# A change to a kernel

A Trainium2 kernel in raw Bass. Each change is traced through the code before it is run; then its result is given, and at the end why.

## The inputs

From the reference program:

~~~python
D_MODEL = 1024
BATCH = 1
SEQ = 256
DEPTH = 1
CTX_LEN = 256
GRID_W = 64
GDN_HEADS = 8
GDN_DK = 64
GDN_DV = 64
SSD_HEADS = 8
SSD_HEADDIM = 64
SSD_GROUPS = 2
SSD_STATE = 128
CONV_W = 5
CHUNK = 64
N_EXPERTS = 32
TOP_K = 4
D_EXPERT = 1024
SWIGLU_LIMIT = 7.0
SWIGLU_ALPHA = 1.702
MOE_BLOCK = 256
EPS = 1e-6
GDN_QK = GDN_HEADS * GDN_DK
GDN_V = GDN_HEADS * GDN_DV
GDN_CONV_CH = 2 * GDN_QK + GDN_V
GDN_COLS = GDN_CONV_CH + GDN_V + 4 * GDN_HEADS
SSD_INNER = SSD_HEADS * SSD_HEADDIM
SSD_BC = SSD_GROUPS * SSD_STATE
SSD_CONV_CH = SSD_INNER + 2 * SSD_BC
SSD_COLS = SSD_CONV_CH + SSD_INNER + 2 * SSD_HEADS
IN_COLS = GDN_COLS + SSD_COLS
D_MIX = GDN_V + SSD_INNER
kernel_name = "hybrid_gdn_ssd_moe_diffusion_layer"
~~~

The reference program's inputs, by name, type and shape:

~~~text
x: float32 [1, 256, 1024]
c: float32 [1, 1024]
ctx: float32 [1, 256, 1024]
c_ctx: float32 [1024]
w_ada: float32 [1, 1024, 6144]
b_ada: float32 [1, 6144]
norm_pre_mix: float32 [1, 1024]
norm_post_mix: float32 [1, 1024]
norm_pre_ffn: float32 [1, 1024]
norm_post_ffn: float32 [1, 1024]
w_in: float32 [1, 1024, 3632]
gdn_conv_w: float32 [1, 5, 1536]
gdn_A_log: float32 [1, 2, 8]
gdn_dt_bias: float32 [1, 2, 8]
gdn_norm_w: float32 [1, 64]
ssd_conv_w: float32 [1, 5, 1024]
ssd_conv_b: float32 [1, 1024]
ssd_A_log: float32 [1, 2, 8]
ssd_dt_bias: float32 [1, 2, 8]
ssd_D: float32 [1, 8]
ssd_norm_w: float32 [1, 512]
w_out: float32 [1, 1024, 1024]
w_router: float32 [1, 1024, 32]
b_router: float32 [1, 32]
w_gate: float32 [1, 32, 1024, 1024]
b_gate: float32 [1, 32, 1024]
w_up: float32 [1, 32, 1024, 1024]
b_up: float32 [1, 32, 1024]
w_down: float32 [1, 32, 1024, 1024]
b_down: float32 [1, 32, 1024]
~~~

## The kernel

This version passes the check below. Parts that the changes do not touch are left out, as marked.

~~~python
from contextlib import ExitStack
import concourse.bass as bass
from concourse import mybir
F32 = mybir.dt.float32
BF16 = mybir.dt.bfloat16
I32 = mybir.dt.int32
ALU = mybir.AluOpType
ACT = mybir.ActivationFunctionType
AX = mybir.AxisListType
P = 128
D = 1024
KT = D // P
CTX = SEQ = 256
ROWS, GRID_W = 4, 64
# ... lines 15 to 17 left out
EPS = 1e-6
# ... lines 19 to 25 left out
ARENA = 53100
LEVELS = (2, 4, 8, 16, 32)
PIECES = 6
FM = ([("k", i, True) for i in range(4)] + [("q", i, False) for i in range(4)]
# ... lines 30 to 35 left out
    if FM[_i][0] in ("v", "xs", "b"):
        TURNED.append(_i)
    if NKQ + 2 <= _i < NKQ + 6:
        TURNED.append(_i - NKQ - 2)
ADA_AT = 11
# ... lines 41 to 47 stand in the diff
                    ("eye96", 32), ("k16", 16)):
        CONSTS[name] = (at, n)
        at += n
    return at
NCONST = _const_layout()
NFIRST = CONSTS["tri"][0]
class Book:
    def __init__(self, old=None):
        self.old = old.new if old else {}
        self.per_old = old.per if old else {}
        self.new, self.per, self.dry = {}, {}, old is None
class Lane:
    def __init__(self, sems, book, name):
        self.sems, self.book, self.name = sems, book, name
        self.sem, self.n, self.turn, self.per = None, 0, None, 1
    def stage(self, name):
        self.sem_name = f"{self.name}_{name}"
        self.sem, self.n, self.turn = self.sems(self.sem_name), 0, None
    def mark(self, *step):
        self.n += 1
        if step:
            key = (self.name,) + step
            assert self.book.new.get(key, (self.sem_name,))[0] == self.sem_name, step
            self.book.new[key] = (self.sem_name, self.n)
        return self.sem, 1
    def own(self):
        return self.sem, self.n if self.turn is None else self.turn * self.per + self.n
    def at(self, who, *step, back=0):
        name, value = self.book.old.get((who,) + step) or self.book.new.get((who,) + step) or (f"{who}_dry", 1)
        assert self.book.dry or (who,) + step in self.book.old, (who, step)
        if name in self.book.per_old:
            value = (self.turn - back) * self.book.per_old[name] + value
        return self.sems(name), value
    def open_loop(self):
        self.per = self.book.per_old.get(self.sem_name, 1)
# ... lines 83 to 85 left out
    def end_turn(self):
        self.book.per[self.sem_name] = self.n
def view(ap, *dims):
    names = "abcdef"[:len(dims)]
    if len(dims) == 1:
        return ap
    return ap.rearrange(f"p ({' '.join(names)}) -> p {' '.join(names)}",
                        **{n: d for n, d in zip(names[:-1], dims[:-1])})
def lay_out_sbuf():
    at = {}
    def put(base, *items):
        for name, n in items:
            assert name not in at
            at[name] = (base, n)
# ... lines 100 to 106 stand in the diff
    put(ops, ("xmT", KT * 768), ("modp", 4 * 512), ("modq", 512), ("ada", 2 * 4096), ("win", 3 * 1024),
        ("xh", D), ("pad", 2 * 520), ("conv", 2 * 512), ("nrm", 6 * 512), ("sc", 256), ("wsm", 384))
    g = put(ops, ("MT", 2 * 2048), ("attnT", 2048))
    assert g == at["modp"][0]
    g = put(g, ("DT", 4 * 512), ("X0", 1024), ("XT0", 1024), ("Q", 1024), ("XTf", 2048),
            ("Xn", 512), ("Tn", 512), ("kdS", 4096), ("US", 4096), ("WT", 2048), ("keG", 4 * 512))
    free = CONSTS["qmask"][0]
    free = put(free, ("Z21", 128), ("T1", 128), ("own", 96), ("mX", 64), ("mQ", 64), ("negc", 128), ("tric", 128))
    assert free <= CONSTS["qmask"][0] + 256 * LEVELS.index(16)
    put(at["x"][0], ("tmp", 1024), ("Ysym", 512), ("Z8", 256), ("Y8", 256))
    put(at["Xn"][0], ("O", 1024))
    put(at["WT"][0], ("yt", 4 * 512), ("mixT", KT * 256))
    put(at["kdS"][0], ("wout", KT * D))
    e = put(keep, ("h", 2 * D), ("hp", 3 * D), ("wr", 256), ("bias", 3 * 512), ("acc", 2 * D), ("hid", 6 * 512))
    assert at["wr"][0] >= at["k_tm"][0] and at["bias"][0] + at["bias"][1] <= at["xs_tm"][0]
    put(at["hid"][0], ("mix", 2 * D))
    put(e, ("hT", KT * 256))
    e = put(e, ("xcT", 512), ("hidT", 512), ("y", 512), ("GT", 256), ("Sg", 256))
    put(e, ("Sb", 64), ("route", 1500), ("ring", PIECES * 4096))
    return at
AT = lay_out_sbuf()
def layer_program(nc, book, x, ctx, consts, cc, b_ada, w_ada, wfm, wz, wsm, cols, small, wrow, w_out, w_router,
                  w_gate, w_up, w_down, b_gate, b_up, b_down, out):
    stack = ExitStack()
    with stack:
        arena = stack.enter_context(nc.sbuf_tensor("arena", [P, ARENA], F32))
        intab = stack.enter_context(nc.sbuf_tensor("intab", [1, 96], I32))
        ps = [stack.enter_context(nc.psum_tensor(f"bank{i}", [P, 512], F32))[:, :] for i in range(8)]
        known = {}
        def sems(name):
            if name not in known:
                known[name] = stack.enter_context(nc.semaphore(name))
            return known[name]
        def area(name, lo=0, n=None):
            base, size = AT[name]
            n = size - lo if n is None else n
            assert lo + n <= size, name
            return arena[:, base + lo:base + lo + n]
        def const(name, lo=0, n=None):
            base, size = CONSTS[name]
            return area("const", base + lo, size - lo if n is None else n)
        ident = const("ident")
        tri = view(const("tri"), 2, 128)
        neg = view(const("neg"), 2, 128)
        qmask = view(const("qmask"), 5, 2, 128)
        m1t = view(const("m1t"), 2, 128)
        xin = view(area("x"), 2, D)
        rows = view(area("rows"), 4, D)
# ... lines 155 to 160 stand in the diff
        kT = view(area("kT"), 4, 512)
        qT = view(area("qT"), 4, 256)
        bT = view(area("bT"), 2, 512)
        cT = view(area("cT"), 2, 256)
        k_tm, v_tm, xs_tm = (view(area(n), 4, 512) for n in ("k_tm", "v_tm", "xs_tm"))
        b_tm = view(area("b_tm"), 4, 256)
        zs = view(area("z"), 4, 512)
        ctx_in = view(area("k_tm"), 2, D)
        xmT = view(area("xmT"), KT, 768)
        modp, modq = area("modp"), area("modq")
# ... lines 171 to 184 stand in the diff
        def gates(*dims):
            n = 1
            for d in dims:
                n *= d
# ... lines 189 to 191 left out
        modc = gates(16, 2)
        a1 = gates(8, 2)
        ssq = gates(16)
        newt = gates(4, 16)
# ... lines 196 to 201 left out
        Gc, gl, eG, ekd, egl = (gates(4, 32) for _ in range(5))
# ... lines 203 to 225 left out
        S, Sx, Se = view(area("MT", 0, 2048), 4, 512), area("XT0", 0, 512), view(area("X0"), 2, 512)
# ... lines 227 to 245 left out
        bias = area("bias").bitcast(BF16).rearrange("p (m d) -> p m d", m=3)
# ... lines 247 to 292 left out
        def lane(name):
            return Lane(sems, book, name)
        def barrier(eng, me, name):
            for other in ("pe", "act", "dve", "pool", "sp"):
# ... lines 297 to 303 left out
        def _(sp):
            L = lane("sp")
            ready = {}
            def load(name, dst, src):
                n = ready[name] = ready.get(name, 0) + 1
                sp.dma_start(dst, src).then_inc(sems(f"in_{name}"), 16)
# ... lines 310 to 330 stand in the diff
            for i in range(3):
                load(f"win{i}", area("win", i * 1024, 1024), wfm[i])
            load("wrow", area("rows", 0, 3 * D), wrow)
            def load_brow(which):
                load(f"brow{which}", brow[which], b_ada[:, D * (which + 2):D * (which + 3)].broadcast_to([P, D]))
            sp.wait_ge(*L.at("dve", "xh", 3))
            for which in range(3):
                load_brow(which)
            for i in range(3, NFM):
                sp.wait_ge(*L.at("pe", "fm", i - 3))
                load(f"win{i % 3}", area("win", (i % 3) * 1024, 1024), wfm[i])
                use = i - ADA_AT + 5
                if 4 <= use < 12:
                    sp.wait_ge(*(L.at("pe", "z", use - 4) if use < 6 else L.at("pe", "slot", use - 2)))
                    load_ada(use)
                if i == NKQ + 6:
                    sp.wait_ge(*L.at("pool", "kT", NKQ - 1))
                    load_brow(3)
            L.stage("proj")
            sp.wait_ge(*L.own())
            sp.nop().then_inc(*L.mark("end", "proj"))
            barrier(sp, L, "proj")
            sp.wait_ge(*L.at("pe", "scattered", 1))
            load("x", xin, x.rearrange("(t p) d -> p t d", p=P))
            w_out_v = w_out.rearrange("(k p) n -> p k n", p=P)
            sp.wait_ge(*L.at("pe", "KV", 6))
# ... lines 357 to 359 left out
            sp.wait_ge(*L.at("pe", "O", 1))
            load("wout1", wout[:, 4:8], w_out_v[:, 4:8])
            sp.wait_ge(*L.at("pe", "Y", 1))
# ... lines 363 to 365 left out
            def piece(n, expert):
                m, c = order[n]
                src = halves[m][bass.ds(expert, 1), c].rearrange("e p n -> p (e n)")
                sp.dma_start(ring[:, n].rearrange("p k n -> p (k n)"), src).then_inc(sems(f"in_ring{n}"), 16)
            sp.wait_ge(*L.at("pe", "mixT", 0, 1))
            for n in range(3):
                piece(n, 0)
            sp.wait_ge(*L.at("pe", "low"))
            piece(3, 0)
            sp.wait_ge(*L.at("dve", "b_parts"))
# ... lines 376 to 378 left out
            sp.wait_ge(*L.at("pe", "m", 1, 1))
# ... lines 380 to 382 left out
            def pieces(blocks, expert):
                L.begin_turn(blocks)
                for n in range(PIECES):
                    sp.wait_ge(*L.at("pe", "piece", n))
                    piece(n, expert)
            sp.wait_ge(*L.at("dve", "table"))
            with sp.Fori(1, E_N) as i:
                pieces(sp.value_load(intab[0:1, bass.ds(i + (BLOCKS - 1), 1)], min_val=1, max_val=BLOCKS - 1), i)
            L.turn = None
            for t in range(2):
                sp.wait_ge(*L.at("dve", "out", t))
                sp.dma_start(out[t * P:t * P + P, :], hm[:, t]).then_inc(sems("stored"), 16)
            sp.wait_ge(sems("stored"), 32)
        @block.tensor
        def _(pe):
            L = lane("pe")
            mm = nc.tensor.matmul
# ... lines 400 to 478 stand in the diff
            small_of(2, 32, 48)
            small_of(3, 32, 48)
            def cumulate():
                pe.wait_ge(*L.at("dve", "gA"))
# ... lines 483 to 496 left out
            def fm(i):
# ... lines 498 to 503 left out
                for k in range(KT):
# ... lines 505 to 508 left out
                    dst = ps[i % 2][:, 0:512 if both else 256]
                    if both:
                        dst = view(dst, 2, 256)
# ... lines 512 to 515 left out
            def norms():
                for i in range(NKQ):
# ... lines 518 to 522 left out
                    mm(bk[:, 0:w], const("same"), norm_of(i), start=True, stop=True).then_inc(*L.mark("ssq", i))
            def turn(i):
                kind, j, both = FM[i]
                n = TURNED.index(i)
                pe.wait_ge(*(L.at("pool", "kT", i) if kind == "k" else L.at("act", "silu", i)))
                if n >= 2:
                    pe.wait_ge(*L.at("act", "turned", TURNED[n - 2]))
                src = kT[:, j] if kind == "k" else bT[:, j] if kind == "b" else conv[:, i % 2]
# ... lines 531 to 568 left out
            def gram(t):
                if t == 3:
                    pe.wait_ge(*L.at("dve", "MT", 3))
                first = 6 if t == 2 else 2
# ... lines 573 to 994 left out
            pe.wait_ge(*L.at("dve", "acc", back=1))
            L.stage("end")
            scatter().then_inc(*L.mark("back1"))
        @block.scalar
# ... lines 999 to 1012 stand in the diff
            def prepare(function):
                act.wait_ge(*L.own())
                f(spare, const("eps"), function).then_inc(*L.mark())
            L.stage("proj")
            act.wait_ge(*L.at("in", "cc", 1))
            cin = area("sc", 0, 16)
            f(newt[:, 0, :], cin, ACT.Exp, scale=-1.0).then_inc(*L.mark("ec"))
            act.wait_ge(*L.at("in", "const", 1))
# ... lines 1021 to 1027 stand in the diff
                    act.wait_ge(*L.own())
                    f(area("conv"), src[:, t], ACT.Square, accum_out=ssq[:, first + t:first + t + 1]).then_inc(*L.mark("ssq", first + t))
# ... lines 1030 to 1051 stand in the diff
            act.wait_ge(*L.at("pe", "sm"))
            f(sm.rearrange("p a b -> p (a b)"), ps[3][:, 0:192], ACT.Copy).then_inc(*L.mark("sm"))
            act.wait_ge(*L.own())
            f(beta, sm[:, :, 0:16], ACT.Exp, scale=-1.0).then_inc(*L.mark("eb"))
            act.wait_ge(*L.at("dve", "absy"))
            f(tsp[:, 0], tsp[:, 0], ACT.Exp, scale=-1.0).then_inc(*L.mark("u"))
# ... lines 1058 to 1060 left out
            def silu_of(i):
# ... lines 1062 to 1064 left out
                dst = {"k": kT, "q": qT, "b": bT, "c": cT}[kind][:, j] if kind in "kqbc" else conv[:, i % 2, 0:w]
                f(dst, conv[:, i % 2, 0:w], ACT.Silu).then_inc(*L.mark("silu", i))
            def turned_of(i):
# ... lines 1068 to 1070 left out
                dst = {"k": k_tm, "v": v_tm, "xs": xs_tm, "b": b_tm}[kind][:, :, 128 * j:128 * j + 128]
                f(dst, view(ps[4 + n % 2][:, :], 4, 128), ACT.Copy).then_inc(*L.mark("turned", i))
            for i in range(NFM + 1):
                if i < NFM:
# ... lines 1075 to 1078 left out
                    f(pad[:, i % 2, 0:w, 2:258], view(ps[i % 2][:, 0:256 * w], w, 256) if both
                      else ps[i % 2][:, 0:256].rearrange("p (a b) -> p a b", a=1), ACT.Copy).then_inc(*L.mark("pad", i))
                    if i <= NKQ + 1:
                        silu_of(i)
                if i == NKQ + 1:
                    for m in range(NKQ):
                        act.wait_ge(*L.at("pe", "ssq", m))
                        bk = ps[(2, 7, 3, 6)[m % 4]]
                        f(norm_of(m), bk[:, 0:512 if FM[m][2] else 256], ACT.Ln, bias=const("eps")).then_inc(*L.mark("ln", m))
                    act.wait_ge(*L.own())
                    for m in range(NKQ):
                        f(norm_of(m), norm_of(m), ACT.Exp, scale=-0.5,
                          bias=const("lnq") if FM[m][0] == "q" else const("zero")).then_inc(*L.mark("rn", m))
# ... lines 1092 to 1100 left out
                if ADA_AT <= i < ADA_AT + 8:
                    use = i - ADA_AT + 4
                    act.wait_ge(*L.at("pe", "ada", use))
                    if use > 4:
                        act.wait_ge(*L.at("pe", "row", use - 1))
                    f(modq, ps[3][:, :], ACT.Copy).then_inc(*L.mark("mod", use))
# ... lines 1107 to 1147 left out
            def ssd_steps(G):
                t, d = divmod(G, 2)
                act.wait_ge(*L.at("dve", "smt", G))
                for head in range(H):
                    f(sM[:, G, head], sM[:, G, head], ACT.Copy,
                      scale=sp_[:, 2 + t, 16 + 8 * d + head:17 + 8 * d + head]).then_inc(*L.mark("sM", G))
            def ssd_weigh(t, d):
                act.wait_ge(*L.at("pool", "wss"))
                act.wait_ge(*L.at("pe", "W", 3))
                for head in range(H):
                    f(xw[1][:, t - 2, d, head, :], xs_tm[:, t, 64 * head:64 * head + 64], ACT.Copy,
                      scale=wss[:, t, 8 * d + head:8 * d + head + 1]).then_inc(*L.mark("xw", t, d))
# ... lines 1160 to 1186 left out
            def mixed_out(m, t):
                act.wait_ge(*L.at("pe", "mixT", m, t))
                src = view(ps[1][:, :], 4, 128)
                if m == 0:
                    f(mixT[:, 0:4, 128 * t:128 * t + 128], src, ACT.Copy).then_inc(*L.mark("mixT", m, t))
                else:
                    for k in range(4):
                        dst = mixT[:, 4 + k, :].rearrange("p (r w) -> p w r", r=ROWS)[:, 32 * t:32 * t + 32, :]
# ... lines 1195 to 1282 left out
            for t in range(2):
                act.wait_ge(*L.at("dve", "sum", t))
                act.wait_ge(*L.own())
                f(area("hid", 0, D), acc[:, t], ACT.Square, accum_out=newt[:, t, 8:9]).then_inc(*L.mark())
            root_of(8, "r3")
        @block.vector
        def _(dve):
            L = lane("dve")
            v = nc.vector
            def refine(y, root, ms, tmp, scale):
                v.reciprocal(y, root).then_inc(*L.mark())
                dve.wait_ge(*L.own())
                v.tensor_scalar(tmp[:, 0:1], ms, scale, EPS, ALU.mult, ALU.add).then_inc(*L.mark())
                dve.wait_ge(*L.own())
                v.tensor_tensor(tmp[:, 0:1], tmp[:, 0:1], y, ALU.mult).then_inc(*L.mark())
                dve.wait_ge(*L.own())
                v.tensor_tensor(tmp[:, 0:1], tmp[:, 0:1], y, ALU.mult).then_inc(*L.mark())
                dve.wait_ge(*L.own())
                v.tensor_scalar(tmp[:, 0:1], tmp[:, 0:1], -0.5, 1.5, ALU.mult, ALU.add).then_inc(*L.mark())
                dve.wait_ge(*L.own())
                v.tensor_tensor(tmp[:, 1:2], tmp[:, 0:1], y, ALU.mult).then_inc(*L.mark())
                dve.wait_ge(*L.own())
                return tmp[:, 1:2]
# ... lines 1306 to 1316 left out
            def refine_of(sums, ts):
                dve.wait_ge(*L.own())
                v.reciprocal(newt[:, ts, sums + 2:sums + 3], newt[:, ts, sums + 1:sums + 2]).then_inc(*L.mark())
                v.tensor_scalar(newt[:, ts, 11:12], newt[:, ts, sums:sums + 1], 1.0 / D, EPS, ALU.mult, ALU.add).then_inc(*L.mark())
                refine_from(sums, ts)
# ... lines 1322 to 1324 left out
            v.tensor_scalar(newt[:, 0, :], newt[:, 0, :], 1.0, None, ALU.add).then_inc(*L.mark())
            dve.wait_ge(*L.own())
            v.reciprocal(newt[:, 0, :], newt[:, 0, :]).then_inc(*L.mark())
            dve.wait_ge(*L.own())
            dve.wait_ge(*L.at("in", "cc", 1))
            v.tensor_tensor(newt[:, 1, :], area("sc", 0, 16), newt[:, 0, :], ALU.mult).then_inc(*L.mark())
            dve.wait_ge(*L.own())
# ... lines 1332 to 1366 stand in the diff
            v.tensor_scalar(eb1, beta, 1.0, None, ALU.add).then_inc(*L.mark())
            dve.wait_ge(*L.own())
            v.reciprocal(beta, eb1).then_inc(*L.mark())
            for t in range(NT):
# ... lines 1371 to 1383 left out
            v.reciprocal(tsp[:, 1], tsp[:, 1]).then_inc(*L.mark())
# ... lines 1385 to 1395 left out
            def conv_of(i):
# ... lines 1397 to 1402 left out
                dst = conv[:, i % 2, 0:n].rearrange("p (a b) -> p a b", a=w)
                for tap in range(5):
                    src = pad[:, i % 2, 0:w, tap:tap + 256]
                    if tap == 0:
                        if wi >= 12:
                            v.tensor_scalar(dst, src, convw[:, wi, 0:1], convb[:, wi - 12:wi - 11], ALU.mult, ALU.add).then_inc(*L.mark())
                        else:
                            v.tensor_scalar(dst, src, convw[:, wi, 0:1], None, ALU.mult).then_inc(*L.mark())
# ... lines 1411 to 1414 left out
            def row_out(use):
                dve.wait_ge(*L.at("in", "wrow", 1))
# ... lines 1417 to 1456 left out
            def couple(G):
# ... lines 1458 to 1461 left out
                for par in range(2):
# ... lines 1463 to 1466 left out
                    src = bk[:, 256:512] if t == 1 else bk[:, 0:256]
# ... lines 1468 to 1499 left out
                v.tensor_reduce(T1.rearrange("p a b c -> p (a b c)"), view(area("tmp"), 128, 8), AX.X, ALU.add).then_inc(*L.mark())
# ... lines 1501 to 1515 left out
            def spread_inverses(b):
# ... lines 1517 to 1521 left out
                src = ps[4 + b][:, :].rearrange("p (c u) -> p u c", u=32)
# ... lines 1523 to 1567 left out
            def ssd_state(n, d):
                dve.wait_ge(*L.at("pe", "BX", n, d))
                dve.wait_ge(*L.at("pool", "SSe", n, d))
                dst = state_of(n + 1)[:, d]
# ... lines 1572 to 1606 left out
                        v.tensor_copy(nxt[:, 256 * d:256 * d + 256], ps[4 + d][:, 0:256]).then_inc(*L.mark("S", 1))
# ... lines 1608 to 1611 left out
                        v.tensor_tensor(nxt[:, c_], Se[:, n % 2, c_], ps[4 + d][:, 0:256], ALU.add).then_inc(*L.mark("S", n + 1))
# ... lines 1613 to 1620 left out
            O = view(area("O"), 2, 512)
            def read_out(t):
                dve.wait_ge(*L.at("pe", "O", t))
                dve.wait_ge(*L.own())
                o_, tmp = O[:, t], area("Q", 512 * t, 512)
                for d in range(2):
                    for par in range(2):
                        e_ = eG[:, 2 + t, 8 * d + par:8 * d + 8:2].unsqueeze(2).broadcast_to([P, 4, C])
                        dst = (o_ if d == 0 else tmp).rearrange("p (a b c) -> p a b c", a=4, b=2)[:, :, par, :]
# ... lines 1630 to 1634 left out
            def read_out_squares(t):
                o_, tmp = O[:, t], area("Q", 512 * t, 512)
# ... lines 1637 to 1870 left out
            refine_of(8, slice(0, 2))
            for t in range(2):
                r = newt[:, t, 12:13]
                v.scalar_tensor_tensor(out=acc[:, t], in0=acc[:, t], scalar=r, in1=rows[:, 2], op0=ALU.mult, op1=ALU.mult).then_inc(*L.mark())
                dve.wait_ge(*L.own())
                v.tensor_tensor(hm[:, t], acc[:, t], xin[:, t], ALU.add).then_inc(*L.mark("out", t))
        @block.gpsimd
        def _(pool):
# ... lines 1879 to 1890 stand in the diff
                pool.wait_ge(*L.own())
                g_.tensor_copy(negc[r], neg[r, :, 64 * half:64 * half + 64]).then_inc(*L.mark())
                pool.wait_ge(*L.own())
                g_.tensor_copy(tric[r], tri[r, :, 64 * half:64 * half + 64]).then_inc(*L.mark())
            own = view(area("own"), 3, 32)
            for i in range(4):
                r = slice(32 * i, 32 * i + 32)
                pool.wait_ge(*L.own())
                g_.tensor_copy(own[r, 0:2], tri[r, :, 32 * i:32 * i + 32]).then_inc(*L.mark())
                pool.wait_ge(*L.own())
                g_.tensor_copy(own[r, 2], ident[r, 32 * i:32 * i + 32]).then_inc(*L.mark())
                pool.wait_ge(*L.own())
                g_.tensor_copy(mQ[r], qmask[r, LEVELS.index(16), :, 32 * i:32 * i + 32]).then_inc(*L.mark())
            pool.wait_ge(*L.own())
            g_.tensor_scalar(own[:, 2], own[:, 2], 1.5, None, ALU.mult).then_inc(*L.mark())
            for d in range(2):
                pool.wait_ge(*L.own())
                g_.tensor_tensor(mX[:, d], own[:, 1 - d], mQ[:, d], ALU.add).then_inc(*L.mark())
                pool.wait_ge(*L.own())
                g_.tensor_tensor(mX[:, d], mX[:, d], own[:, 2], ALU.subtract).then_inc(*L.mark("masks"))
            for i in range(NKQ):
                kind, j, both = FM[i]
                src = {"k": kT, "q": qT}[kind][:, j]
                pool.wait_ge(*L.at("act", "silu", i))
                pool.wait_ge(*L.own())
                g_.tensor_tensor(norm_of(i), src, src, ALU.mult).then_inc(*L.mark("sq", i))
            for i in range(NKQ):
                kind, j, both = FM[i]
                dst = {"k": kT, "q": qT}[kind][:, j]
                pool.wait_ge(*L.at("act", "rn", i))
                pool.wait_ge(*L.own())
                g_.tensor_tensor(dst, dst, norm_of(i), ALU.mult).then_inc(*L.mark("kT", i))
            pool.wait_ge(*L.at("act", "ekd"))
            pool.wait_ge(*L.own())
            g_.tensor_tensor(ekdb, ekd[:, :, 0:16], beta, ALU.mult).then_inc(*L.mark())
            pool.wait_ge(*L.at("dve", "eglb"))
            for par in range(2):
                r = slice(64 * par, 64 * par + 64)
                for c_ in range(8):
                    for d in range(2):
                        pool.wait_ge(*L.own())
                        g_.tensor_copy(eglS[r, step_of(c_, d), d], eglb[r, c_ % 2, c_ // 2, 8 * d + par:8 * d + 8:2]).then_inc(*L.mark("eglS"))
            def start_decay(G):
                t, d = divmod(G, 2)
                pool.wait_ge(*L.own())
                g_.tensor_tensor(DTs[G], negc[:, d].unsqueeze(1).broadcast_to([P, H, C]),
                                 Gs[:, t, 8 * d:8 * d + 8].unsqueeze(2).broadcast_to([P, H, C]), ALU.subtract).then_inc(*L.mark("NG", G))
# ... lines 1938 to 1940 left out
            pool.wait_ge(*L.at("pe", "ada", 10))
            for G in range(8):
                t, d = divmod(G, 2)
                pool.wait_ge(*L.own())
                g_.tensor_tensor(steps[:, G], tric[:, d].unsqueeze(1).broadcast_to([P, H, C]),
                                 gA[:, t, 8 * d:8 * d + 8].unsqueeze(2).broadcast_to([P, H, C]), ALU.mult).then_inc(*L.mark("steps", G))
# ... lines 1947 to 2009 left out
            for half in range(2):
                r = slice(64 * half, 64 * half + 64)
                pool.wait_ge(*L.own())
                g_.tensor_tensor(view(dskip_eye, H, C)[r], ident[r, 64 * half:64 * half + 64].unsqueeze(1).broadcast_to([64, H, C]),
                                 dskip[r].unsqueeze(2).broadcast_to([64, H, C]), ALU.mult).then_inc(*L.mark())
            def skip(t):
# ... lines 2016 to 2018 left out
                g_.tensor_tensor(s_, s_, dskip_eye, ALU.add).then_inc(*L.mark("skip", t))
            def ssd_fade(n, d):
# ... lines 2021 to 2024 left out
                g_.tensor_tensor(view(state_of(n + 1)[:, d], H, C), view(state_of(n)[:, d], H, C), e_, ALU.mult).then_inc(*L.mark("SSe", n, d))
            fades = {1: ((1, 0), (1, 1)), 2: ((2, 0),), 3: ((2, 1),), 4: ((3, 0),), 5: ((3, 1), (4, 0)),
                     6: ((4, 1), (5, 0), (5, 1), (6, 0), (6, 1))}
            for n in range(1, 7):
# ... lines 2029 to 2032 left out
                g_.tensor_tensor(view(Se[:, n % 2], 8, C), view(cur, 8, C), e_, ALU.mult).then_inc(*L.mark("Se", n))
# ... lines 2034 to 2042 left out
            g_.tensor_tensor(wrs, wr, rcols[:, 0].unsqueeze(2).broadcast_to([P, KT, 32]), ALU.mult).then_inc(*L.mark("wrs"))
            pool.wait_ge(*L.at("in", "b_part", 9))
            g_.memset(acc.rearrange("p a b -> p (a b)"), 0.0).then_inc(*L.mark())
            pool.wait_ge(*L.at("act", "b_all"))
            pool.wait_ge(*L.own())
            g_.tensor_tensor(b_all, b_all, b_rt, ALU.add).then_inc(*L.mark("b_all"))
            pool.wait_ge(*L.at("act", "hparts", 0, 1))
            pool.wait_ge(*L.own())
            g_.tensor_tensor(x1[:, 1], hm[:, 1], hparts[:, 0, 1], ALU.subtract).then_inc(*L.mark("rest", 1))
            pool.wait_ge(*L.at("pe", "logit", 1))
            g_.memset(GT.rearrange("p a b -> p (a b)"), 0.0).then_inc(*L.mark())
            g_.memset(ysb, 0.0).then_inc(*L.mark("zeros"))
def kernel(**inputs):
    import numpy as np
    import concourse.bacc as bacc
    from concourse.bass_utils import run_bass_kernel_spmd
    a = {k: np.asarray(v) for k, v in inputs.items()}
    def all_rows(v):
        return np.broadcast_to(v.reshape(1, -1), (P, v.size))
    def channels(v, n):
        return v.reshape(n, P).T if v.ndim == 1 else v.T.reshape(n, P, -1).transpose(1, 0, 2)
    w_in = a["w_in"][0]
    fm_at = {"q": 0, "k": 512, "v": 1024, "xs": 2080, "b": 2592, "c": 2848}
    def k_tiles(w):
        return w.reshape(KT, P, -1).transpose(1, 0, 2).reshape(P, -1)
# ... lines 2068 to 2076 stand in the diff
    wrow = np.concatenate([all_rows(a[n][0]) for n in ("norm_post_mix", "norm_pre_ffn", "norm_post_ffn")], axis=1)
# ... lines 2078 to 2084 stand in the diff
    arrays = {k: np.ascontiguousarray(v) for k, v in arrays.items()}
    book = None
    for _ in range(2):
        nc = bacc.Bacc("TRN2", target_bir_lowering=False, num_devices=1)
        aps = {k: nc.dram_tensor(f"in_{k}", v.shape, F32, kind="ExternalInput").ap() for k, v in arrays.items()}
        out = nc.dram_tensor("out_0", (SEQ, D), F32, kind="ExternalOutput").ap()
        book = Book(book)
        layer_program(nc, book, out=out, **aps)
    result = run_bass_kernel_spmd(nc, [{f"in_{k}": v for k, v in arrays.items()}], core_ids=[0])
    return result.results[0]["out_0"].reshape(1, SEQ, D)
def constants(np):
    p, q = np.arange(P)[:, None], np.arange(P)[None, :]
    same = (p // C == q // C)
    z = {}
    z["ident"] = (p == q)
    z["tri"] = np.concatenate([same & (p <= q), same & (p >= q)], axis=1)
    reach = [same & (p <= q), same & (p >= q)]
    z["neg"] = np.concatenate([np.where(r, 0.0, -BIG) for r in reach], axis=1)
    z["same"] = same
    z["row"] = np.concatenate([(p == C * half) & (q >= 0) for half in range(2)], axis=1)
    def level(n, d, c, s):
        if d:
            c, s = s, c
        block = (c // (2 * n) == s // (2 * n)) & (c % (2 * n) >= n) & (s % (2 * n) < n)
        return (c == s) * 1.0 - block
# ... lines 2110 to 2116 stand in the diff
    z["slots"] = (q % SLOT) + 0 * p
    z["iota32"] = np.arange(32)[None, :] + 0 * p
    z["eps"] = np.full((P, 1), EPS)
    z["lnq"] = np.full((P, 1), np.log(C ** -0.5))
    z["zero"] = np.zeros((P, 1))
    z["eye96"] = (p % 32 == np.arange(32)[None, :]) & (p < 96)
    z["k16"] = np.arange(16)[None, :] + 0 * p
    return np.concatenate([np.asarray(z[n], np.float32) for n in CONSTS], axis=1)
~~~

## The check

Each version is built for the chip and then run in the instruction-level simulator with its race detector on. The run must end, and the outputs must be finite and agree with the reference within bounds. A version can fail by a data race, a semaphore race, a deadlock, NaN or inf, wrong values, a read of memory that it has not written, or a refusal by the build. The simulator fills memory that was never written with NaN and refuses most reads of bytes that still belong to an earlier tile.

## Change 1, to the kernel above

~~~diff
--- before.py
+++ after.py
@@ -41,7 +41,7 @@
 CONSTS = {}
 def _const_layout():
     at = 0
-    for name, n in (("ident", 128), ("pick", 2), ("first", 32), ("eps", 1), ("lnq", 1), ("zero", 1),
+    for name, n in (("ident", 128), ("pick", 2), ("eps", 1), ("lnq", 1), ("zero", 1),
                     ("tri", 256), ("neg", 256), ("same", 128), ("row", 256),
                     ("qmask", 5 * 256), ("m1t", 256), ("rowb", 128),
                     ("before", 128), ("ones", 128), ("slots", 128), ("iota32", 32),
@@ -100,7 +100,7 @@
             base += n
         assert base <= ARENA, (base, items)
         return base
-    keep = put(0, ("const", NCONST), ("x", 2 * D), ("rows", 4 * D), ("cols", 8 + 20 * 5 + 8),
+    keep = put(0, ("const", NCONST), ("x", 2 * D), ("rows", 4 * D), ("cols", 8 + 20 * 5 + 8 + 16),
                ("small", 720), ("gates", 2304))
     ops = put(keep, ("kT", 4 * 512), ("qT", 4 * 256), ("bT", 2 * 512), ("cT", 2 * 256), ("k_tm", 4 * 512),
               ("v_tm", 4 * 512), ("xs_tm", 4 * 512), ("b_tm", 4 * 256), ("z", 4 * 512))
@@ -155,6 +155,7 @@
         npm = area("cols", 0, 8)
         convw = view(area("cols", 8, 100), 20, 5)
         convb = area("cols", 108, 8)
+        badac = area("cols", 116, 16)
         a_log, dt_b = area("small", 0, 32), area("small", 32, 32)
         dskip, gnw = area("small", 64, 8), area("small", 72, 64)
         snw, b_rt = area("small", 136, 512), area("small", 648, 32)
@@ -171,14 +172,20 @@
         ada = view(area("ada"), 2, KT, 512)
         win = view(area("win"), 3, KT, 128)
         xh = area("xh")
+        def xh_of(t):
+            return xh2 if t % 2 else xh
         pad = view(area("pad"), 2, 2, 260)
         conv = view(area("conv"), 2, 512)
         nrm = area("nrm")
-        bada = area("nrm", 0, 4 * 512)
+        xh2 = area("nrm", D, D)
         brow = [xin[:, 0], rows[:, 3], xin[:, 1], area("nrm", 0, D)]
-        ada_early = [area("xmT", 0, 4096), arena[:, AT["kT"][0]:AT["kT"][0] + 4096]]
+        ada_early = [arena[:, AT["kT"][0]:AT["kT"][0] + 4096], arena[:, AT["v_tm"][0]:AT["v_tm"][0] + 4096]]
+        ada_bank = (0, 3, 1, 2)
+        ada_sem = ("ada0", "ada2", "ada1", "ada3")
+        xt_bank = {2: (4, 5), 3: (6, 7), 0: (5, 7), 1: (0, 1)}
+        z_bank = ((0, 1), (4, 6))
         def ada_of(use):
-            return view(ada_early[use - 2], KT, 512) if use in (2, 3) else ada[:, use % 2]
+            return view(ada_early[use // 2], KT, 512) if use in (1, 3) else ada[:, use // 2] if use < 4 else ada[:, use % 2]
         sct = view(area("sc"), KT, 32)
         wsmt = view(area("wsm"), KT, 48)
         g_at = [0]
@@ -310,21 +317,23 @@
                 book.new[("in", name, n)] = (f"in_{name}", 16 * n)
             load("cc", area("sc", 0, 16), cc)
             load("const", area("const", 0, NFIRST), consts[:, 0:NFIRST])
-            w_ada_v = w_ada.rearrange("(k p) n -> p k n", p=P)
             def load_ada(use):
-                load(f"ada{use % 4 if use < 4 else use % 2}", ada_of(use), w_ada_v[:, :, use * 512:use * 512 + 512])
-            load("bada", bada[0:1, :], b_ada[:, 0:4 * 512])
+                load(ada_sem[use] if use < 4 else f"ada{use % 2}", ada_of(use), w_ada[use])
+            def load_wz(m, half):
+                load(f"wz{m}{half}", ada[:, m, 4 * half:4 * half + 4], wz[m, :, 4 * half:4 * half + 4])
             load_ada(0)
-            load_ada(1)
             load("x", xin, x.rearrange("(t p) d -> p t d", p=P))
             load("cols", area("cols"), cols)
             load_ada(2)
+            sp.wait_ge(*L.at("pe", "slot", 0))
+            load_wz(0, 0)
+            load_ada(1)
             load_ada(3)
-            for m in range(2):
-                sp.wait_ge(*L.at("pe", "slot", m))
-                load(f"ada{m}", ada[:, m], wz[m])
-                if m == 0:
-                    load("ctx", ctx_in, ctx.rearrange("(t p) d -> p t d", p=P))
+            sp.wait_ge(*L.at("pe", "slot", 2))
+            load_wz(1, 0)
+            load_wz(0, 1)
+            load_wz(1, 1)
+            load("ctx", ctx_in, ctx.rearrange("(t p) d -> p t d", p=P))
             load("const", area("const", NFIRST), consts[:, NFIRST:])
             load("small", area("small"), small)
             load("wsm", area("wsm"), wsm)
@@ -400,79 +409,84 @@
             L.stage("proj")
             def ada_chunk(use, bank):
                 if use < 4:
-                    pe.wait_ge(*L.at("in", f"ada{use}", 1))
+                    pe.wait_ge(*L.at("in", ada_sem[use], 1))
                 else:
-                    pe.wait_ge(*L.at("in", f"ada{use % 2}", use // 2 + 1))
-                if 2 <= use < 4:
-                    pe.wait_ge(*L.at("act", "mod", use - 2))
-                if use < 4:
-                    pe.wait_ge(*L.at("in", "bada", 1))
-                    mm(ps[bank][0:32, :], const("first")[0:1, :], bada[0:1, 512 * use:512 * use + 512], start=True, stop=False)
+                    pe.wait_ge(*L.at("in", f"ada{use % 2}", use // 2))
+                if use == 3:
+                    pe.wait_ge(*L.at("dve", "modc", 0))
                 for k in range(KT):
                     g = k % 4
                     last = mm(ps[bank][32 * g:32 * g + 32, :], sct[:, k, :], ada_of(use)[:, k, :],
-                              start=(k < 4 and (g > 0 or use >= 4)), stop=(k >= 4))
+                              start=k < 4, stop=(k >= 4))
                 last.then_inc(*L.mark("ada", use))
                 book.new[("pe", "slot", use)] = book.new[("pe", "ada", use)]
             pe.wait_ge(*L.at("in", "const", 1))
             pe.wait_ge(*L.at("dve", "sct"))
             def mod_columns(use):
                 pe.wait_ge(*L.at("act", "mod", use))
+                bank = ps[2 + use % 2]
                 for i in range(4 * use, 4 * use + 4):
-                    last = mm(ps[2][:, 2 * i:2 * i + 2], modp[:, 128 * i:128 * i + 128], const("pick"),
+                    last = mm(bank[:, 2 * i:2 * i + 2], modp[:, 128 * i:128 * i + 128], const("pick"),
                               start=True, stop=True)
-                last.then_inc(*L.mark("modc"))
-            def rows_turned(n, t):
+                last.then_inc(*L.mark("modc", use))
+            def rows_turned(t):
                 pe.wait_ge(*L.at("dve", "xh", t))
-                if n >= 2:
-                    pe.wait_ge(*L.at("act", "xmT", (2, 3, 0, 1)[n - 2]))
-                    pe.wait_ge(*L.at("dve", "xmT", (2, 3, 0, 1)[n - 2]))
+                if t == 0:
+                    for before in (2, 3):
+                        pe.wait_ge(*L.at("act", "xmT", before))
+                        pe.wait_ge(*L.at("dve", "xmT", before))
+                if t == 1:
+                    pe.wait_ge(*L.at("act", "z", 1))
                 for k in range(KT):
-                    last = nc.tensor.transpose(ps[4 + 2 * (n % 2) + k // 4][:, (k % 4) * 128:(k % 4) * 128 + 128],
-                                               xh[:, 128 * k:128 * k + 128], ident)
+                    last = nc.tensor.transpose(ps[xt_bank[t][k // 4]][:, (k % 4) * 128:(k % 4) * 128 + 128],
+                                               xh_of(t)[:, 128 * k:128 * k + 128], ident)
                 last.then_inc(*L.mark("xT", t))
-            ada_chunk(0, 0)
-            ada_chunk(1, 1)
-            mod_columns(0)
-            ada_chunk(2, 0)
-            mod_columns(1)
-            rows_turned(0, 2)
-            rows_turned(1, 3)
-            ada_chunk(3, 1)
-            mod_columns(2)
-            mod_columns(3)
             smp = view(ps[3][:, 0:192], 4, 48)
-            def z_of(m, t):
-                pe.wait_ge(*L.at("in", f"ada{m}", 2))
+            def z_of(m, t, half):
+                pe.wait_ge(*L.at("in", f"wz{m}{half}", 1))
                 if m:
-                    pe.wait_ge(*L.at("pool", "perm"))
-                    pe.wait_ge(*L.at("act", "z", t))
+                    pe.wait_ge(*L.at("pool", "perm", half))
                 else:
-                    pe.wait_ge(*L.at("act", "xmT", 2 + t))
-                    pe.wait_ge(*L.at("dve", "xmT", 2 + t))
+                    pe.wait_ge(*L.at("act", "xmT" if half else "xmTA", 2 + t))
+                    pe.wait_ge(*L.at("dve", "xmT" if half else "xmTA", 2 + t))
                 base = 256 + 256 * m + 128 * t
-                for k in range(KT):
-                    last = mm(ps[t], xmT[:, k, base:base + 128], ada[:, m, k, :], start=(k == 0), stop=(k == KT - 1))
-                last.then_inc(*L.mark("zt", m, t))
-                book.new[("pe", "z", m)] = book.new[("pe", "zt", m, t)]
+                for k in range(4 * half, 4 * half + 4):
+                    last = mm(ps[z_bank[m][t]], xmT[:, k, base:base + 128], ada[:, m, k, :], start=(k == 0), stop=(k == KT - 1))
+                if half:
+                    last.then_inc(*L.mark("zt", m, t))
+                    book.new[("pe", "z", m)] = book.new[("pe", "zt", m, t)]
             def small_of(t, lo, hi):
                 base = t * 128 if lo == 0 else 512 + (t - 2) * 128
                 for k in range(KT):
                     last = mm(smp[:, t, lo:hi], xmT[:, k, base:base + 128], wsmt[:, k, lo:hi],
                               start=(k == 0), stop=(k == KT - 1))
                 last.then_inc(*L.mark("sm"))
-            z_of(0, 0)
-            z_of(0, 1)
-            rows_turned(2, 0)
+            ada_chunk(0, ada_bank[0])
+            mod_columns(0)
+            rows_turned(2)
+            ada_chunk(2, ada_bank[2])
+            rows_turned(3)
+            mod_columns(2)
+            z_of(0, 0, 0)
+            z_of(0, 1, 0)
+            ada_chunk(1, ada_bank[1])
+            ada_chunk(3, ada_bank[3])
+            mod_columns(1)
+            z_of(1, 0, 0)
+            mod_columns(3)
+            z_of(1, 1, 0)
+            z_of(0, 0, 1)
+            z_of(0, 1, 1)
+            rows_turned(0)
             pe.wait_ge(*L.at("in", "wsm", 1))
             small_of(2, 0, 32)
-            z_of(1, 0)
-            rows_turned(3, 1)
+            z_of(1, 0, 1)
+            rows_turned(1)
             small_of(3, 0, 32)
             pe.wait_ge(*L.at("act", "xmT", 0))
             pe.wait_ge(*L.at("dve", "xmT", 0))
             small_of(0, 0, 48)
-            z_of(1, 1)
+            z_of(1, 1, 1)
             pe.wait_ge(*L.at("act", "xmT", 1))
             pe.wait_ge(*L.at("dve", "xmT", 1))
             small_of(1, 0, 48)
@@ -999,14 +1013,14 @@
         def _(act):
             L = lane("act")
             f = nc.scalar.activation
-            def xt_out(L, f, t, n):
+            def xt_out(t, ks, step):
                 act.wait_ge(*L.at("pe", "xT", t))
-                act.wait_ge(*L.at("dve", "a1"))
+                act.wait_ge(*L.at("dve", "a1", 0 if ks[0] == 0 and t >= 2 else 1))
                 j = 0 if t >= 2 else 1
                 base = {2: 256, 3: 384, 0: 0, 1: 128}[t]
-                for k in range(KT // 2):
-                    src = ps[4 + 2 * (n % 2) + k // 4][:, (k % 4) * 128:(k % 4) * 128 + 128]
-                    f(xmT[:, k, base:base + 128], src, ACT.Identity, scale=a1[:, k, j:j + 1], bias=modc[:, k, j:j + 1]).then_inc(*L.mark("xmT", t))
+                for k in ks:
+                    src = ps[xt_bank[t][k // 4]][:, (k % 4) * 128:(k % 4) * 128 + 128]
+                    f(xmT[:, k, base:base + 128], src, ACT.Identity, scale=a1[:, k, j:j + 1], bias=modc[:, k, j:j + 1]).then_inc(*L.mark(step, t))
             def root_of(sums, step):
                 act.wait_ge(*L.own())
                 f(newt[:, 0:2, sums + 1:sums + 2], newt[:, 0:2, sums:sums + 1], ACT.Sqrt, scale=1.0 / D, bias=const("eps")).then_inc(*L.mark(step))
@@ -1021,7 +1035,7 @@
             prepare(ACT.Sqrt)
             def mod_out(use):
                 act.wait_ge(*L.at("pe", "ada", use))
-                f(modp[:, 512 * use:512 * use + 512], ps[use % 2][:, :], ACT.Copy).then_inc(*L.mark("mod", use))
+                f(modp[:, 512 * use:512 * use + 512], ps[ada_bank[use]][:, :], ACT.Copy).then_inc(*L.mark("mod", use))
             def rstd(name, first, src):
                 act.wait_ge(*L.at("in", name, 1))
                 for t in range(2):
@@ -1030,22 +1044,24 @@
                 act.wait_ge(*L.own())
                 f(ssq[:, 4 + first:6 + first], ssq[:, first:first + 2], ACT.Sqrt, scale=1.0 / D, bias=const("eps")).then_inc(*L.mark("rstd0", first))
                 book.new[("act", "rstd0", first + 1)] = book.new[("act", "rstd0", first)]
+            rstd("x", 2, xin)
             mod_out(0)
+            mod_out(2)
+            for t in (2, 3):
+                xt_out(t, (0, 1), "xmTA")
             mod_out(1)
-            rstd("x", 2, xin)
-            mod_out(2)
             mod_out(3)
+            for t in (2, 3):
+                xt_out(t, (4, 5), "xmT")
             def z_out(m, t):
                 act.wait_ge(*L.at("pe", "zt", m, t))
-                f(zs[:, 2 * m + t], ps[t][:, :], ACT.Silu).then_inc(*L.mark("z", 2 * m + t))
-            xt_out(L, f, 2, 0)
-            xt_out(L, f, 3, 1)
+                f(zs[:, 2 * m + t], ps[z_bank[m][t]][:, :], ACT.Silu).then_inc(*L.mark("z", 2 * m + t))
             rstd("ctx", 0, ctx_in)
             z_out(0, 0)
             z_out(0, 1)
-            xt_out(L, f, 0, 2)
+            xt_out(0, range(4), "xmT")
             z_out(1, 0)
-            xt_out(L, f, 1, 3)
+            xt_out(1, range(4), "xmT")
             z_out(1, 1)
             act.wait_ge(*L.at("in", "small", 1))
             f(nega, a_log, ACT.Exp).then_inc(*L.mark("eA"))
@@ -1332,35 +1348,55 @@
             v.memset(area("sc"), 0.0).then_inc(*L.mark())
             dve.wait_ge(*L.own())
             v.tensor_copy(sct[:, :, 0:2], newt[:, 1, :].rearrange("p (k j) -> p k j", j=2)).then_inc(*L.mark("sct"))
-            def normed(n, t):
-                dve.wait_ge(*L.at("act", "rstd0", t))
-                r = refine(ssq[:, 8 + t:9 + t], ssq[:, 4 + t:5 + t], ssq[:, t:t + 1], newt[:, 2, 2 * t:2 * t + 2], 1.0 / D)
-                if n:
-                    dve.wait_ge(*L.at("pe", "xT", (2, 3, 0, 1)[n - 1]))
-                dve.wait_ge(*L.at("in", "x" if t >= 2 else "ctx", 1))
-                v.tensor_scalar(xh, xin[:, t - 2] if t >= 2 else ctx_in[:, t], r, None, ALU.mult).then_inc(*L.mark("xh", t))
-            def xt_out(n, t):
+            def normed(first, name):
+                dve.wait_ge(*L.at("act", "rstd0", first))
+                ts = slice(first, first + 2)
+                y, ms, tmp = newt[:, 2, 2:4], ssq[:, ts], newt[:, 2, 4:8]
+                v.reciprocal(y, ssq[:, 4 + first:6 + first]).then_inc(*L.mark())
+                v.tensor_scalar(tmp[:, 0:2], ms, 1.0 / D, EPS, ALU.mult, ALU.add).then_inc(*L.mark())
+                for _ in range(2):
+                    dve.wait_ge(*L.own())
+                    v.tensor_tensor(tmp[:, 0:2], tmp[:, 0:2], y, ALU.mult).then_inc(*L.mark())
+                dve.wait_ge(*L.own())
+                v.tensor_scalar(tmp[:, 0:2], tmp[:, 0:2], -0.5, 1.5, ALU.mult, ALU.add).then_inc(*L.mark())
+                dve.wait_ge(*L.own())
+                v.tensor_tensor(tmp[:, 2:4], tmp[:, 0:2], y, ALU.mult).then_inc(*L.mark())
+                dve.wait_ge(*L.own())
+                dve.wait_ge(*L.at("in", name, 1))
+                for n in range(2):
+                    if first == 0:
+                        dve.wait_ge(*L.at("pe", "xT", 2 + n))
+                    v.tensor_scalar(xh_of(n), (xin if first else ctx_in)[:, n], tmp[:, 2 + n:3 + n], None, ALU.mult).then_inc(*L.mark("xh", first + n))
+            def xt_out(t, ks, step):
                 dve.wait_ge(*L.at("pe", "xT", t))
                 j, base = (0, 128 * t) if t >= 2 else (1, 128 * t)
-                for k in range(KT // 2, KT):
-                    src = ps[5 + 2 * (n % 2)][:, (k % 4) * 128:(k % 4) * 128 + 128]
-                    v.tensor_scalar(xmT[:, k, base:base + 128], src, a1[:, k, j:j + 1], modc[:, k, j:j + 1], ALU.mult, ALU.add).then_inc(*L.mark("xmT", t))
-            normed(0, 2)
-            normed(1, 3)
-            dve.wait_ge(*L.at("pe", "modc"))
-            v.tensor_copy(modc, view(ps[2][:, 0:32], 16, 2)).then_inc(*L.mark())
-            dve.wait_ge(*L.own())
-            dve.wait_ge(*L.at("in", "cols", 1))
-            for j in range(2):
-                v.scalar_tensor_tensor(out=a1[:, :, j], in0=modc[:, 8:16, j], scalar=1.0, in1=npm,
-                                             op0=ALU.add, op1=ALU.mult).then_inc(*L.mark("a1"))
-            dve.wait_ge(*L.own())
-            xt_out(0, 2)
-            xt_out(1, 3)
-            normed(2, 0)
-            normed(3, 1)
-            xt_out(2, 0)
-            xt_out(3, 1)
+                for k in ks:
+                    src = ps[xt_bank[t][k // 4]][:, (k % 4) * 128:(k % 4) * 128 + 128]
+                    v.tensor_scalar(xmT[:, k, base:base + 128], src, a1[:, k, j:j + 1], modc[:, k, j:j + 1], ALU.mult, ALU.add).then_inc(*L.mark(step, t))
+            def modulation(half):
+                dve.wait_ge(*L.at("pe", "modc", half))
+                dve.wait_ge(*L.at("pe", "modc", 2 + half))
+                four = slice(4 * half, 4 * half + 4)
+                dst = modc.rearrange("p (s k) j -> p s k j", s=2)[:, :, four]
+                src = view(ps[2 + half][:, 0:32], 2, 8, 2)[:, :, four]
+                bias_ = view(badac, 2, 8)[:, :, four].unsqueeze(3).broadcast_to([P, 2, 4, 2])
+                dve.wait_ge(*L.at("in", "cols", 1))
+                v.tensor_tensor(dst, src, bias_, ALU.add).then_inc(*L.mark("modc", half))
+                dve.wait_ge(*L.own())
+                for j in range(2):
+                    v.scalar_tensor_tensor(out=a1[:, four, j], in0=modc[:, 8 + 4 * half:12 + 4 * half, j], scalar=1.0, in1=npm[:, four],
+                                           op0=ALU.add, op1=ALU.mult).then_inc(*L.mark("a1", half))
+                dve.wait_ge(*L.own())
+            normed(2, "x")
+            modulation(0)
+            for t in (2, 3):
+                xt_out(t, (2, 3), "xmTA")
+            modulation(1)
+            for t in (2, 3):
+                xt_out(t, (6, 7), "xmT")
+            normed(0, "ctx")
+            for t in range(2):
+                xt_out(t, range(4, KT), "xmT")
             dve.wait_ge(*L.at("act", "eA"))
             v.tensor_scalar(nega, nega, -1.0, None, ALU.mult).then_inc(*L.mark())
             dve.wait_ge(*L.at("act", "eb"))
@@ -1879,12 +1915,14 @@
             L = lane("pool")
             g_ = nc.gpsimd
             L.stage("proj")
-            pool.wait_ge(*L.at("act", "xmT", 3))
-            pool.wait_ge(*L.at("dve", "xmT", 3))
-            for r in range(ROWS):
-                dst = xmT[:, :, 512:768].rearrange("p k (w r) -> p k w r", r=ROWS)[:, :, :, r]
-                pool.wait_ge(*L.own())
-                g_.tensor_copy(dst, xmT[:, :, 256 + 64 * r:320 + 64 * r]).then_inc(*L.mark("perm"))
+            for half, step in enumerate(("xmTA", "xmT")):
+                pool.wait_ge(*L.at("act", step, 3))
+                pool.wait_ge(*L.at("dve", step, 3))
+                for r in range(ROWS):
+                    four = slice(4 * half, 4 * half + 4)
+                    dst = xmT[:, four, 512:768].rearrange("p k (w r) -> p k w r", r=ROWS)[:, :, :, r]
+                    pool.wait_ge(*L.own())
+                    g_.tensor_copy(dst, xmT[:, four, 256 + 64 * r:320 + 64 * r]).then_inc(*L.mark("perm", half))
             pool.wait_ge(*L.at("in", "const", 2))
             for half in range(2):
                 r = slice(64 * half, 64 * half + 64)
@@ -2068,9 +2106,10 @@
     wfm = np.stack([k_tiles(w_in[:, fm_at[k] + 128 * j:fm_at[k] + 128 * j + 128]) for k, j, _ in FM])
     wz = np.stack([k_tiles(w_in[:, c0:c0 + 512]).reshape(P, KT, 512) for c0 in (1536, 2080 + 1024)])
     wsm = k_tiles(np.concatenate([w_in[:, 2048:2080], w_in[:, 2080 + 1536:2080 + 1552]], axis=1))
+    wada = np.stack([k_tiles(a["w_ada"][0][:, c0:c0 + 512]).reshape(P, KT, 512) for c0 in range(0, 6 * D, 512)])
     cols = np.concatenate([channels(a["norm_pre_mix"][0], 8),
                            channels(np.concatenate([a["gdn_conv_w"][0], a["ssd_conv_w"][0]], axis=1), 20).reshape(P, 100),
-                           channels(a["ssd_conv_b"][0], 8)], axis=1)
+                           channels(a["ssd_conv_b"][0], 8), channels(a["b_ada"][0, 0:2 * D], 16)], axis=1)
     small = np.concatenate([all_rows(a[n][0]) for n in ("gdn_A_log", "ssd_A_log", "gdn_dt_bias", "ssd_dt_bias",
                                                         "ssd_D", "gdn_norm_w", "ssd_norm_w", "b_router")]
                            + [np.zeros((P, 40), np.float32)], axis=1)
@@ -2078,7 +2117,7 @@
     cc = np.stack([a["c"][0].reshape(KT, P), a["c_ctx"].reshape(KT, P)]).transpose(2, 1, 0).reshape(P, 2 * KT)
     arrays = {
         "x": a["x"][0], "ctx": a["ctx"][0], "consts": constants(np), "cc": cc, "b_ada": a["b_ada"],
-        "w_ada": a["w_ada"][0], "wfm": wfm, "wz": wz, "wsm": wsm, "cols": cols, "small": small, "wrow": wrow,
+        "w_ada": wada, "wfm": wfm, "wz": wz, "wsm": wsm, "cols": cols, "small": small, "wrow": wrow,
         "w_out": a["w_out"][0], "w_router": k_tiles(a["w_router"][0]), "w_gate": a["w_gate"][0], "w_up": a["w_up"][0],
         "w_down": a["w_down"][0], "b_gate": a["b_gate"][0], "b_up": a["b_up"][0], "b_down": a["b_down"][0],
     }
@@ -2110,7 +2149,6 @@
     z["qmask"] = np.concatenate([level(n, d, p, q) for n in LEVELS for d in range(2)], axis=1)
     z["m1t"] = np.concatenate([level(1, d, q, p) for d in range(2)], axis=1)
     z["pick"] = (p % 32 == np.arange(2)[None, :])
-    z["first"] = (np.arange(32)[None, :] < 2) & (p == 0)
     z["rowb"] = (p % 32 == 0) & (q >= 0)
     z["before"] = (p < q)
     z["ones"] = np.ones((P, P))
~~~

### Trace

1. The diff, in its order:
- `first` leaves CONSTS (32 columns). `cols` grows by 16, so `keep` falls by 16 columns. `badac` is cols 116:132.
- `xh_of` is added, with `xh2 = area("nrm", D, D)`. `ada_early` moves to kT.. and v_tm... `ada_bank`, `ada_sem`, `xt_bank` and `z_bank` are new.
- SP: `bada` goes, w_ada arrives pretiled, wz is loaded in four halves, and ctx is loaded later.
- PE: the bias matmul goes, columns go to bank 2 or 3, and z is cut into halves over banks 0, 1, 4, 6. The order changes.
- ACT and DVE: `xt_out` takes `ks` and a step. `normed` does two row tiles together. `modulation(half)` adds the bias.
- Pool: `perm` runs in two halves.
- Host: `wada` and a wider `cols`.

2. Do the sizes agree? kT+qT+bT is 2048+1024+1024 = 4096 columns and v_tm+xs_tm is 2048+2048 = 4096, so each early slot fits, and ctx_in in k_tm is outside both. Host cols are 8+100+8+16 = 132, the new area size. `xh2` is nrm 1024:2048 of 3072. `wada` has 6144/512 = 12 tiles of [128, 8, 512], matching `w_ada[use]`. These close.

3. Are the DMA semaphores right? Use 0 takes ada0, use 1 ada2, use 2 ada1, use 3 ada3. Use 4 is the second load on ada0 and waits for `use // 2` = 2; use 5 is the second on ada1, also 2; use 6 is ada0's third, 3. Every half of wz has its own semaphore. Half loads into `ada[:, 0]` follow slot 0, those into `ada[:, 1]` slot 2. No count is short.

4. Is SP in a cycle with PE? Slot 0 needs cc, const and ada0, all issued earlier. Before chunk 2, PE needs `mod` 0 and `xh` 2; these need ada0 and x. Slot 2 then needs ada2's successor in the list, namely use 2 on ada1, also issued earlier. `z_of(0, 0, 0)` needs wz00, issued after slot 0. There is no cycle.

5. Is the modulation correct? Uses 0 and 2 put columns i = 0..3 and 8..11 into bank 2; uses 1 and 3 put 4..7 and 12..15 into bank 3. `modulation(0)` waits for modc 0 and 2 and reads bank 2 at k 0:4 for both s. `modulation(1)` waits for 1 and 3 and reads bank 3. `channels(..., 16)` gives channel 128*i+p, the same index. The bias is added once, and `start=k < 4` opens each of four quadrants. The `tensor_tensor` has one PSUM and one SBUF input. `in cols` is awaited. Values agree.

6. Are banks reused too early by PE?
- Bank 0 is read by `mod_out(0)`; PE waited mod 0 before z(0,0).
- Bank 1 is read by `mod_out(2)`; mod 2 was awaited.
- Bank 2 before chunk 3: `L.at("dve", "modc", 0)`.
- Bank 3 before `mod_columns(1)`: mod 1.
- Bank 4 for z(1,0) and bank 6 for z(1,1) follow the xmTA 2 and 3 waits of both readers.
- Banks 5 and 7 for rows 0 follow xmT 2 and 3; banks 0 and 1 for rows 1 follow act z 1.

No other start lands in banks 0, 1, 4 or 6 while their half sums are open. `small_of` enters bank 3 after dve xmT 2, later on DVE than modulation(1). PE's bank reuse is ordered.

7. Is `normed` safe? y, tmp[0:2] and tmp[2:4] are each separated by `dve.wait_ge(*L.own())`. For ctx, n = 0 waits pe xT 2 before xh and n = 1 waits xT 3 before xh2. xh2 is overwritten by Pool's `sq` only after a silu, behind fm and hence behind the transposes of row 1. The later brow loads still wait xh 3. Closed.

8. Is `perm` safe? Half 0 copies k 0:4 after xmTA 3 from ACT and DVE; in-order marks cover tile 2 too. Half 1 follows xmT 3. z(1, t, half) waits for the matching perm. `small_of(2, 32, 48)` comes after perm 1 was awaited. Closed.

9. Who reads the transposed banks? Rows 2 put k 0..3 in bank 4 through `ps[xt_bank[t][k // 4]]`. ACT calls `xt_out(t, (0, 1), "xmTA")` and reads bank 4 columns 0:256. DVE calls `xt_out(t, (2, 3), "xmTA")` and reads bank 4 columns 256:512. Does anything order them? ACT waits pe xT 2 and dve a1 0. DVE marks a1 0, waits for its own count, and then starts bank 4. Neither waits for the other's xmTA mark. Both are released by the same a1 completion and read all 128 partitions, so bank and quadrants coincide.

10. The old split gave ACT k 0..3 in bank 4 or 6 and DVE k 4..7 in bank 5 or 7. The new one puts both engines on bank 4 for t = 2 and bank 6 for t = 3. It repeats on banks 5 and 7, where ACT takes (4, 5) and DVE (6, 7). Rows 0 and 1 stay apart: ACT on 5 and 0, DVE on 7 and 1. The Trainium skill, in "PSUM — Partial Sum Buffer", says that two engines on one bank and quadrant at once collide even when both read and their columns differ, and that this raises an error and corrupts readers. Bytes are disjoint, so only a bank-level check would report it.

11. Left-out waits in `fm` and in the later `ada_chunk` calls cannot be checked. Banks 0 and 1 are anyway behind the printed xmT 1 waits.

12. Sizes, counts, bias, bank recycling by PE and operand lifetimes all close. What remains is the unordered ACT and DVE access to banks 4 to 7, met as soon as a1 0 completes. The forecast is a PSUM bank conflict. The doubt is whether the checker applies the rule to two reads of disjoint columns; if it does not, nothing else found would stop a pass.

Verdict before the run: it fails with a data race (chance of passing: 52 in 100).

### Result

The version failed with a data race.

~~~text
PsumBankConflict: PSUM bank conflict (core 0): DVE READ(bank4) and the earlier Activation READ(bank4) both use PSUM bank 4, partitions 0-31, and nothing orders them: the earlier instruction is Activation instruction #9 and engine DVE is only synchronized with Activation instructions through #7.
Prior Instruction I-4083 : ACT Activation out=[dt.float32@arena_set+27305:[[53100, 128], [1, 128]]] in=[dt.float32@bank4_set+128:[[512, 128], [1, 128]], dt.float32@arena_set+10155:[[53100, 128], [1, 1]], dt.float32@arena_set+10187:[[53100, 128], [1, 1]], 0] func=ActivationFunctionType.Identity  update:S[act_proj]++1
Current Instruction I-4749 : DVE TensorScalarPtr wait:S[pe_proj]>=3 out=[dt.float32@arena_set+28073:[[53100, 128], [1, 128]]] in=[dt.float32@bank4_set+256:[[512, 128], [1, 128]], dt.float32@arena_set+10189:[[53100, 128], [1, 1]], dt.float32@arena_set+10157:[[53100, 128], [1, 1]]] op0=AluOpType.mult reverse0=False op1=AluOpType.add reverse1=False apply_transpose=False is_tensor_scalar_addr=False is_scalar_tensor_tensor=False is_tensor_tensor_scan=False negate_second_output=False  update:S[dve_proj]++1
~~~

## Trying a fix

Steps 9 and 10 found this. Current DVE I-4749 reads bank4 from column 256; prior ACT I-4083 reads bank4 from column 128. DVE knows Activation only through #7, against #9. One reader per bank would do: ACT takes tile 2 (banks 4, 5), DVE tile 3 (6, 7).

~~~diff
--- before.py
+++ after.py
@@ -1048,10 +1048,10 @@
             mod_out(0)
             mod_out(2)
-            for t in (2, 3):
-                xt_out(t, (0, 1), "xmTA")
+            xt_out(2, range(4), "xmTA")
+            book.new[("act", "xmTA", 3)] = book.new[("act", "xmTA", 2)]
             mod_out(1)
             mod_out(3)
-            for t in (2, 3):
-                xt_out(t, (4, 5), "xmT")
+            xt_out(2, range(4, KT), "xmT")
+            book.new[("act", "xmT", 3)] = book.new[("act", "xmT", 2)]
             def z_out(m, t):
                 act.wait_ge(*L.at("pe", "zt", m, t))
@@ -1390,9 +1390,9 @@
             normed(2, "x")
             modulation(0)
-            for t in (2, 3):
-                xt_out(t, (2, 3), "xmTA")
+            xt_out(3, range(4), "xmTA")
+            book.new[("dve", "xmTA", 2)] = book.new[("dve", "xmTA", 3)]
             modulation(1)
-            for t in (2, 3):
-                xt_out(t, (6, 7), "xmT")
+            xt_out(3, range(4, KT), "xmT")
+            book.new[("dve", "xmT", 2)] = book.new[("dve", "xmT", 3)]
             normed(0, "ctx")
             for t in range(2):
~~~

Banks 4 to 7 now have one reading engine each in both halves, so no ACT and DVE pair remains there. Both engines still write eight k slices per half between them. The copied book entries keep every existing wait on both tiles valid, and those waits cover all work and add no cycle: half 0 needs only a1 0. The remaining risk is a later fault that this stop hid, or one in left-out lines. Chance of passing: 82 in 100.

The patched version passed the check.

The run confirms that one reader per bank closes the conflict; it was not run on a chip, and no hunk was tested alone. The patch cures the fault. It gives up sharing each tile between the engines, and `z_of(0, 0, half)` now also waits for DVE's tile 3, more than it needs. "half 0 needs only a1 0" is false: ACT also waits for `xT` 2, DVE for `xT` 3. "every existing wait" guesses at left-out lines.

## Why change 1 failed

The deciding rule is the message's, and the Trainium skill's PSUM page agrees: two engines on one bank and quadrant collide even when both read disjoint columns. Before the change each bank had one reader, so these reads needed no wait. A chip would be harmed too where the reads overlap in time: the page reports an error status and mostly wrong data for the readers.

The trace in hindsight. The forecast was right, though it gave a pass 52 in 100. Steps 9 and 10 decided it, and they hold. Step 12's doubt, whether the checker applies the rule to two reads of disjoint columns, is settled by the message: it does. Step 11 rests on left-out waits, and step 7's account of when Pool overwrites `xh2` rests partly on left-out lines, the definition of `norm_of` among them. The trace named no second fault beyond the same sharing on banks 5, 6 and 7, which the patched version does not have.

To carry over. When a change re-splits the evacuation of a PSUM result between ACT and DVE, list the bank each engine reads per step and require an order between them, by a direct wait or through another engine, wherever both touch one bank and quadrant, even for reads of disjoint columns.
